# A change to a kernel

A Trainium2 kernel in Tile. Each change is traced through the code before it is run; then its result is given, and at the end why.

## The inputs

From the reference program:

~~~python
D_MODEL = 1024
BATCH = 1
SEQ = 512
DEPTH = 2
DEC_BATCH = 1
DEC_SEQ = 32
PAST_LEN = 512
CHUNK = 64
N_META = 16
D_MIX = D_MODEL
HD_ATT = 64
D_ATT = D_MIX // 2
H_ATT = D_ATT // HD_ATT
IDX_HEADS = 8
IDX_DIM = 64
TOPK_MAX = 256
HD_ML = 128
D_ML = D_MIX - D_ATT
H_ML = D_ML // HD_ML
CONV_W = 4
ROPE_THETA = 10000.0
Q_BLOCK = 16
EPS = 1e-6
SPLITS = (D_ATT, D_ATT, D_ATT, D_ATT, IDX_HEADS * IDX_DIM, IDX_DIM, IDX_HEADS,
          D_ML, D_ML, D_ML, D_ML, H_ML, H_ML)
D_IN = sum(SPLITS)
kernel_name = "hybrid_dsa_mlstm_stream_step"
_drawn_inputs = setup_inputs
def setup_inputs(seed: int = 0) -> dict:
    key = jax.random.key(seed)
    ks = jax.random.split(key, 24)
    nrm = jax.random.normal
    f32 = jnp.float32
    return {
        "x_prompt": nrm(ks[0], (BATCH, SEQ, D_MODEL), f32),
        "x_sample": nrm(ks[1], (DEC_BATCH, DEC_SEQ, D_MODEL), f32),
        "cache_k": nrm(ks[2], (DEPTH, DEC_BATCH, PAST_LEN, H_ATT, HD_ATT), f32),
        "cache_v": nrm(ks[3], (DEPTH, DEC_BATCH, PAST_LEN, H_ATT, HD_ATT), f32),
        "cache_kidx": nrm(ks[4], (DEPTH, DEC_BATCH, PAST_LEN, IDX_DIM), f32),
        "state_C": 0.5 * nrm(ks[5], (DEPTH, DEC_BATCH, H_ML, HD_ML, HD_ML), f32),
        "state_n": 0.5 * nrm(ks[6], (DEPTH, DEC_BATCH, H_ML, HD_ML), f32),
        "state_m": nrm(ks[7], (DEPTH, DEC_BATCH, H_ML), f32),
        "state_conv": nrm(ks[8], (DEPTH, DEC_BATCH, CONV_W - 1, D_ML), f32),
        "meta": nrm(ks[9], (N_META, D_MODEL), f32),
        "norm_g": 1.0 + 0.02 * nrm(ks[10], (DEPTH, D_MODEL), f32),
        "w_in": nrm(ks[11], (DEPTH, D_MODEL, D_IN), f32) * D_MODEL ** -0.5,
        "q_norm_g": 1.0 + 0.02 * nrm(ks[12], (DEPTH, HD_ATT), f32),
        "k_norm_g": 1.0 + 0.02 * nrm(ks[13], (DEPTH, HD_ATT), f32),
        "conv_w": nrm(ks[14], (DEPTH, CONV_W, D_ML), f32) * CONV_W ** -0.5,
        "conv_b": 0.02 * nrm(ks[15], (DEPTH, D_ML), f32),
        "wq_m": nrm(ks[16], (DEPTH, H_ML, HD_ML, HD_ML), f32) * HD_ML ** -0.5,
        "wk_m": nrm(ks[17], (DEPTH, H_ML, HD_ML, HD_ML), f32) * HD_ML ** -0.5,
        "b_igate": 0.1 * nrm(ks[18], (DEPTH, H_ML), f32),
        "b_fgate": jnp.linspace(3.0, 6.0, H_ML, dtype=f32)[None, :] + 0.1 * nrm(ks[19], (DEPTH, H_ML), f32),
        "head_norm_g": 1.0 + 0.02 * nrm(ks[20], (DEPTH, D_ML), f32),
        "skip": 1.0 + 0.02 * nrm(ks[21], (DEPTH, D_ML), f32),
        "w_out": nrm(ks[22], (DEPTH, D_MIX, D_MODEL), f32) * D_MIX ** -0.5,
    }
def setup_inputs(seed=0):
    import zlib
    import numpy as np
    out = dict(_drawn_inputs(seed))
    spreads = {}
    factors = {'state_n': 3.348, 'q_norm_g': 8.0, 'k_norm_g': 2.743, 'head_norm_g': 8.0, 'skip': 6.807}
    for name, (base, spread) in spreads.items():
        noise = np.random.default_rng([zlib.crc32(name.encode()), seed]).standard_normal(out[name].shape)
        drawn = base * np.exp(spread * noise) if base else spread * noise
        out[name] = jnp.asarray(drawn.astype(out[name].dtype))
    for name, factor in factors.items():
        out[name] = (out[name] * factor).astype(out[name].dtype)
    return out
~~~

## The kernel

This version passes the check below. Parts that the changes do not touch are left out, as marked.

~~~python
from contextlib import ExitStack
import numpy as np
import concourse.bacc as _bacc
import concourse.bass as bass
import concourse.tile as tile
from concourse import mybir
F32 = mybir.dt.float32
F32R = mybir.dt.float32r
BF = mybir.dt.bfloat16
I32 = mybir.dt.int32
AF = mybir.ActivationFunctionType
OP = mybir.AluOpType
P = 128
DEPTH = 2
DM = 1024
KT = DM // P
NTOK = 560
NS, NMETA, SEQ, PAST = 32, 16, 512, 512
EPS = 1e-6
NEG = -3.0e38
MASKED = -1.0e30
ROWS = [P, P, P, P, NS + NMETA]
COL = [48, 176, 304, 432, 0]
ORDER = [4, 0, 1, 2, 3]
HALVES = [(0, 304, [4, 0, 1]), (304, 560, [2, 3])]
SEGS = [(0, 32), (32, 48), (48, 176), (176, 304), (304, 432), (432, 560)]
NKEYS = [144, 272, 400, 528, 560]
XKEYS = [208, 336, 464, 560]
XROWS = [P, P, P, 96]
IDX_SCALE = 64 ** -0.5 * 8 ** -0.5
def _pieces():
    r = lambda a, b: np.arange(a, b)
    ps = [("KI", np.concatenate([r(2560, 2624), np.tile(r(4684, 4688), 8), r(4680, 4684), r(2624, 2632)]))]
    f = lambda n, o: [(f"{n}{i}", r(o + P * i, o + P * i + P)) for i in range(4)]
    qi, u, q, k, om, z, g = f("I", 2048), f("U", 2632), f("Q", 0), f("K", 512), f("O", 3656), f("Z", 4168), f("G", 1536)
    t = lambda n, o: [(f"{n}0", r(o, o + 256)), (f"{n}1", r(o + 256, o + 512))]
    ps = qi[:2] + ps + qi[2:] + u + t("M", 3144) + [k[0], q[0], k[1], q[1]] + t("V", 1024)
    return ps + om + [k[2], q[2]] + z + [k[3], q[3]] + g
PIECES = _pieces()
WIDTH = {n: len(c) for n, c in PIECES}
WIDTH.update({f"Y{i}": P for i in range(8)})
WORDER = [n for n, _ in PIECES] + [f"Y{i}" for i in range(8)]
WOFF = {}
_o = 0
for _n in WORDER:
    WOFF[_n] = _o
    _o += KT * WIDTH[_n]
WTOT = _o
BUFS = {'wraw': 3,
        'whi': 5,
        'wlo': 5,
        'tok': 11,
        'at': 11,
        'h': 16,
        'm2': 9,
        'fr': 2,
        'fx': 2,
        'lg': 4,
        'gt': 3,
        'pt': 2,
        'cnp': 2,
        'sm': 6,
        'smn': 8,
        'smk': 6,
        'sta': 3,
        'pmx': 2,
        'pmt': 3,
        'm8': 7,
        'qx': 2}
PR = [{'Q': 760000,
       'n': 375000,
       'I': 255000,
       'J': 383000,
       'R': 196000,
       'X': 309000,
       'N': 312000,
# ... lines 77 to 115 left out
SPARE = [(4, 7), (4, 6, 7)]
PSMODES = [{("pj",): 2, ("sc",): 2, ("tp",): 2, ("pv",): 2}, {("pj",): 2, ("sc", "tp", "pv"): 6},
           {("pj",): 3, ("sc", "tp", "pv"): 5}, {("pj",): 2, ("sc",): 2, ("tp", "pv"): 4},
           {("pj",): 2, ("sc", "pv"): 4, ("tp",): 2}, {("pj",): 3, ("sc", "pv"): 3, ("tp",): 2},
           {("pj", "sc", "tp", "pv"): 8}, {("pj",): 2, ("sc", "tp"): 4, ("pv",): 2}]
SHIFT = [{'S1': 17,
          'V0': 1,
# ... lines 123 to 217 left out
LAST = [3, 3]
OPT = {'mh0': 0,
# ... lines 220 to 370 left out
       'mn1': 0,
       'mr0': 0,
       'mr1': 0,
       'mw0': 1,
       'mw1': 1,
       'wK0': 0,
       'wK1': 1,
       'wQ0': 0,
       'wQ1': 1,
       'an0': 1,
       'an1': 1,
       'an00': 1,
       'an01': 2,
       'an10': 1,
       'an11': 1,
       'am0': 0,
       'am1': 2,
       'ap00': 0,
       'ap01': 1,
       'ap10': 0,
       'ap11': 0,
       'ao0': 0,
       'ao1': 1,
       'aq0': 0,
       'aq1': 0,
       'sp00': 1,
       'sp01': 2,
       'sq00': 0,
       'sq01': 0,
       'sp10': 1,
       'sp11': 0,
       'sq10': 1,
# ... lines 403 to 411 left out
STEPS = [
# ... lines 413 to 423 left out
def body(ctx, tc, nc, d):
    pool = ctx.enter_context(tc.tile_pool(name="sb", bufs=1))
    pp = ctx.enter_context(tc.tile_pool(name="ps", bufs=1, space=bass.MemoryType.PSUM))
    dr = ctx.enter_context(tc.tile_pool(name="dr", bufs=1, space=bass.MemoryType.DRAM))
    cnt = {}
    def T(tag, shape, dt=F32, name=None):
        tag = swap.get(tag, tag)
        cnt[tag] = cnt.get(tag, 0) + 1
        return pool.tile(shape, dt, tag=tag, bufs=BUFS.get(tag, 1), name=name or f"{tag}_{cnt[tag]}")
    def PS(tag, shape=(P, 512)):
        m = PSMODES[OPT["psm"]]
        tag = [t for t in m if tag in t][0]
        n = m[tag]
        tag = "".join(tag)
        cnt[tag] = cnt.get(tag, 0) + 1
        return pp.tile(list(shape), F32, tag=tag, bufs=n, name=f"{tag}_{cnt[tag]}")
    class prio:
        counters = {}
        def __init__(self, base):
            self.base = base
        def __enter__(self):
            self.saved = tc.cur_priority
            tc.cur_priority = prio.counters.get(self.base, self.base)
        def __exit__(self, *a):
            prio.counters[self.base] = tc.cur_priority
            tc.cur_priority = self.saved
            return False
    act, dve, gps, pe = nc.scalar, nc.vector, nc.gpsimd, nc.tensor
    def acopy(out, in_, scale=1.0):
        return act.activation(out, in_, AF.Copy, scale=scale)
    def E(site, l):
        return (dve, gps)[OPT[f"{site}{l}"]]
    def copy(site, l, out, in_, scale=1.0):
        o = OPT[f"{site}{l}"]
        if o == 0:
            return acopy(out, in_, scale)
        if isinstance(scale, float) and scale == 1.0:
            return (dve, gps)[o - 1].tensor_copy(out, in_)
        return (dve, gps)[o - 1].tensor_scalar(out, in_, scale, None, op0=OP.mult)
    def dma(out, in_):
        return nc.sync.dma_start(out, in_)
    def dap(t, off, ap):
        return bass.AP(tensor=t.tensor, offset=t.offset + off, ap=ap)
    def V4(t, n=P):
        return t[:, :4 * n].rearrange("p (h e) -> p h e", h=4)
    wtiles = {}
    H, HY, HC = {}, {}, {}
    swap, off = {}, [0]
    def load_piece(l, name, base=1000):
        w = WIDTH[name]
        kk = 512 // w
        his, los = [], []
        with prio(l * 1000000 + base):
            for q in range(KT // kk):
                cut = lambda t: t[:, :kk * w].rearrange("p (k e) -> p k e", k=kk)
                raw, hi, lo = cut(T("wraw", [P, 512])), cut(T("whi", [P, 512], F32R)), cut(T("wlo", [P, 512], F32R))
                dma(raw, dap(d["w"], l * P * WTOT + WOFF[name] + q * kk * w, [[WTOT, P], [w, kk], [1, w]]))
                copy("wh" + name[0], l, hi, raw)
                o = OPT[f"wl{name[0]}{l}"]
                (gps if o == 2 or (o == 1 and q % 2) else dve).tensor_tensor(lo, raw, hi.bitcast(F32), op=OP.subtract)
                his.append(hi)
                los.append(lo)
        wtiles[l, name] = his, los, kk
    def mm_tok(l, name, j, dst, rc):
        his, los, kk = wtiles[l, name]
        R, c0 = ROWS[j], COL[j]
        ps = PS("pj")
        with prio(l * 1000000 + PR[l][name[0]] + off[0]):
            for k in range(KT):
                wh, wl = his[k // kk][:, k % kk], los[k // kk][:, k % kk]
                first, last = k == 0, k == KT - 1
                if j == 4:
                    hc = HC[l][:, k]
                    pair = [(ps[:112, :256], hc, wh), (ps[:48, :256], hc[:, 0:48], wl)]
                    pair = pair if first else pair[::-1]
                    for i, (o, h, w) in enumerate(pair):
                        pe.matmul(o, h, w, start=(first and i == 0), stop=(last and i == 1))
                    continue
                hh, hl = (t[:, c0:c0 + R] for t in H[k])
                pe.matmul(ps[:R, :256], hh, wh, start=first, stop=False)
                pe.matmul(ps[:R, :256], hh, wl, start=False, stop=False)
                pe.matmul(ps[:R, :256], hl, wh, start=False, stop=last)
        with prio(l * 1000000 + PR[l]["D"]):
            cut = lambda t: t if len(dst.shape) == 2 else t.rearrange("p (h e) -> p h e", h=dst.shape[1])
            if j == 4:
                acopy(dst, cut(ps[64:112, :256]))
                dve.tensor_tensor(dst, dst, cut(ps[:48, :256]), op=OP.add)
                gps.tensor_scalar(dst, dst, rc[:48, 4:5], None, op0=OP.mult)
            else:
                acopy(dst, cut(ps[:R, :256]), rc[:R, j:j + 1])
    def mm_feat(l, *names, flip=False, tags=("pj",)):
        outs = [[PS(t)[:WIDTH[n], :c1 - c0] for c0, c1, _ in HALVES] for n, t in zip(names, tags)]
        for i in range(2):
# ... lines 517 to 528 left out
    def pair_split(site, l, src, hi, lo):
        copy(f"{site}a", l, hi, src)
        E(f"{site}b", l).tensor_tensor(lo, src, hi.bitcast(F32), op=OP.subtract)
    def stack_split(site, l, src, dst):
        for s in range(2):
            own, oth = slice(64 * s, 64 * s + 64), slice(64 - 64 * s, 128 - 64 * s)
            copy(f"{site}a{s}", l, dst[s][own], src[own])
            E(f"{site}b{s}", l).tensor_tensor(dst[s][oth], src[own], dst[s][own].bitcast(F32), op=OP.subtract)
    def dup_split(site, l, src, hi, lo, c0):
        for s in range(2):
            own, oth = slice(64 * s, 64 * s + 64), slice(64 - 64 * s, 128 - 64 * s)
            copy(f"{site}a{s}", l, hi[s][own], src[own])
            E(f"{site}b{s}", l).tensor_tensor(lo[s][own], src[own], hi[s][own].bitcast(F32), op=OP.subtract)
            for t in (hi[s], lo[s]):
                dma(t[oth, c0:].bitcast(F32), t[own, c0:].bitcast(F32))
    def rsqrt(v, n, tag, eng):
        R = v.shape[0]
# ... lines 546 to 560 left out
    def rope(site, l, v, n):
        rot = T("fx", [P, NTOK])[:32 * n]
        for b in range(n):
            o = b ^ 1
            dma(rot[32 * b:32 * b + 32], v[32 * o:32 * o + 32])
        E(f"r{site}a", l).tensor_tensor(rot, rot, sinT[:32 * n], op=OP.mult)
        E(f"r{site}b", l).tensor_tensor(v, v, cosT[:32 * n], op=OP.mult)
        E(f"r{site}c", l).tensor_tensor(v, v, rot, op=OP.add)
    scratch = dr.tile([DEPTH, 2, 4, NTOK], F32, name="scratch")
    xscr = dr.tile([KT, P, NTOK], F32, name="xscr")
    kscr = dr.tile([DEPTH, 4, 10, P], F32, name="kscr")
    hmscr = dr.tile([DEPTH, 4, P, NTOK], F32, name="hmscr")
    c2scr = dr.tile([DEPTH, 4, P, NTOK], F32, name="c2scr")
# ... lines 574 to 596 left out
        ps = PS("tp")
# ... lines 598 to 603 left out
        for c0, c1, js in HALVES:
# ... lines 605 to 610 left out
    def layer(l, x_in, sums):
        B = l * 1000000
# ... lines 613 to 630 left out
        def proj_i(p):
            qraw[p] = T("tok", [P, NTOK])
            for ps, (c0, c1, _) in zip(mm_feat(l, f"I{p}"), HALVES):
                with prio(B + PR[l]["D"]):
                    copy("ie", l, qraw[p][:, c0:c1], ps)
# ... lines 636 to 655 left out
        with prio(B + PR[l]["J"]):
# ... lines 657 to 684 left out
            for g in range(2):
                dve.tensor_scalar(wsel[:, g], blk4, psw[:, 48 + g:49 + g], None, op0=OP.mult)
            qs = T("at", [P, NTOK], F32R)
        score = [T(f"score{x}", [P, (208, 336, NTOK, NTOK)[x]])[:, :XKEYS[x]] for x in range(4)]
        last = {}
        def index_pair(p):
            qt = [T("at", [P, NTOK], F32R) for _ in range(2)]
            qx = T("qx", [P, P], F32R)
            if p == 0:
                last[0] = T("wk", [P, NTOK])
            with prio(B + PR[l]["R"] + off[0]):
                rope("I", l, qraw[p], 4)
                stack_split("si", l, qraw[p], qt)
                for s in range(2):
                    o = 64 * p + 32 * s
                    gps.tensor_copy(qs[:, o:o + 32], qt[s][:, 0:32])
                    copy("qx", l, qx[:, 64 * s:64 * s + 64], qt[s][:, 496:560])
            with prio(B + PR[l]["X"] + off[0]):
                for x in (3, 0, 1, 2):
                    S = min(XKEYS[x], 528)
                    heads = 1 if x == 3 else 2
                    r = [T("lg", [P, NTOK]) for _ in range(heads)]
                    c = 112 + P * x
                    for a, b in [(0, S)] if S <= 512 else [(0, S // 2), (S // 2, S)]:
                        n = max(b - a, 256)
                        for s in range(heads):
                            q = qx if x == 3 else qt[s][:, c:c + P]
                            ps = PS("pv" if s else "sc")
                            for t in range(2):
                                pe.matmul(ps[:, :n], q, kip[t][:, 32 + a:32 + a + n], start=(t == 0), stop=(t == 1))
                            if OPT[f"xr{x}{s}{l}"]:
                                dve.tensor_scalar(r[s][:, a:b], ps[:, :b - a], IDX_SCALE, 0.0, op0=OP.mult, op1=OP.max)
                            else:
                                act.activation(r[s][:, a:b], ps[:, :b - a], AF.Relu, scale=IDX_SCALE)
                    for s in range(heads):
                        w = wx[:, x, p:p + 1] if x == 3 else wx[:, x, 2 * p + s:2 * p + s + 1]
# ... lines 721 to 725 left out
                if p == 3:
                    o = score[3][0:64, 0:528]
                    acopy(o, last[0][64:128, 0:528])
                    E("xs", l).tensor_tensor(o, o, last[0][0:64, 0:528], op=OP.add)
        def index_sample():
            with prio(B + PR[l]["N"] + off[0]):
                r = [T("lg", [P, NTOK]) for _ in range(2)]
                for a, b in ((0, 280), (280, 560)):
                    for g in range(2):
                        ps = PS("pv" if g else "sc")
                        for t in range(2):
                            pe.matmul(ps[:, :280], qs[:, P * g:P * g + P], kis[t][:, a:b], start=(t == 0), stop=(t == 1))
                        act.activation(r[g][:, a:b], ps[:, :280], AF.Relu, scale=IDX_SCALE)
                    ps = PS("tp")
                    for g in range(2):
                        pe.matmul(ps[:32, :280], wsel[:, g], r[g][:, a:b], start=(g == 0), stop=(g == 1))
                    acopy(score[3][64:96, a:b], ps[:32, :280])
        qz = [T(f"qz{i}", [P, P], F32R) for i in range(2)]
        mb = [T(f"mb{j}", [P, NKEYS[j]], BF) for j in range(5)]
        with prio(B + 500000):
            gps.memset(mb[0][0:64, 0:80], 0.0)
            for o in (32, 96):
                gps.memset(mb[4][o:o + 32], 0.0)
                gps.memset(mb[4][o:o + 16], MASKED)
                gps.memset(mb[4][o:o + 16, 32:48], 0.0)
            for t in qz:
                gps.memset(t.bitcast(F32), 0.0)
            for j in range(4):
                gps.memset(mb[j][0:64, NKEYS[j] - 64:NKEYS[j]], MASKED)
        def top(x):
            with prio(B + PR[l]["T"] + off[0]):
                R, S = XROWS[x], XKEYS[x]
                if x == 3:
                    gps.memset(score[3][0:64, 528:560], NEG)
                else:
                    gps.memset(score[x][0:64, S - 64:S], NEG)
                wk = T("wk", [P, NTOK])
                src = score[x][:R]
                for _ in range(16):
                    m8 = T("m8", [P, 8])
                    dve.max(m8[:R], src)
                    dve.match_replace(out=wk[:R, :S], in_to_replace=m8[:R], in_values=src, imm_value=NEG)
                    src = wk[:R, :S]
                if x == 3:
                    m8 = T("m8", [P, 8])
                    dve.max(m8[64:96], wk[64:96, :S])
                    dve.match_replace(out=wk[64:96, :S], in_to_replace=m8[64:96], in_values=wk[64:96, :S],
                                      imm_value=NEG)
                parts = [(x, 64, 0, 64, 0, 0, NKEYS[x])]
                if x < 3:
                    parts.append((x + 1, 0, 64, 64, 0, 0, S))
                else:
                    parts += [(4, 0, 64, 32, 0, 528, 32), (4, 0, 64, 32, 32, 0, 16), (4, 0, 64, 32, 48, 16, 512)]
                    parts += [(4, 64, *t[2:]) for t in parts[1:]]
                for jj, o0, i0, m, co, ci, n in parts:
                    o = mb[jj][o0:o0 + m, co:co + n]
                    dve.tensor_tensor(o, wk[i0:i0 + m, ci:ci + n], score[x][i0:i0 + m, ci:ci + n], op=OP.is_equal)
                    acopy(o, o, MASKED)
        ta, te = T("ta", [P, 5, 4]), T("te", [P, 5, 2, 4])
        def gates():
            with prio(B + PR[l]["E"] + off[0]):
                ga = T("m2", [P, NTOK])[0:4]
                dve.scalar_tensor_tensor(ga, lf, -1.0, lf, op0=OP.mult, op1=OP.max)
                act.activation(ga, ga, AF.Exp, scale=-1.0)
                act.activation(ga, ga, AF.Ln, bias=1.0)
                dve.scalar_tensor_tensor(lf, lf, 0.0, ga, op0=OP.min, op1=OP.subtract)
                bcum, mt = T("m2", [P, NTOK])[0:4], T("m2", [P, NTOK])[0:4]
                for a, b in SEGS:
                    dve.tensor_tensor_scan(bcum[:, a:b], lf[:, a:b], lf[:, a:b], 0.0, op0=OP.add, op1=OP.min)
                dve.tensor_tensor_scan(mt[:, 0:32], lf[:, 0:32], ig[:, 0:32], smi, op0=OP.add, op1=OP.max)
                dve.tensor_tensor_scan(mt[:, 32:560], lf[:, 32:560], ig[:, 32:560], 0.0, op0=OP.add, op1=OP.max)
                dma(d["sample_m"][l], mt[:, 31:32])
                dma(d["prompt_m"][l], mt[:, 559:560])
                qt = T("lg", [P, NTOK])
                gps.memset(qt, 0.0)
                dve.tensor_tensor(qt[0:4], ig, bcum, op=OP.subtract)
# ... lines 802 to 809 left out
                dve.tensor_scalar(qt[64:68], mt, -1.0, None, op0=OP.mult)
                act.activation(ib, ib, AF.Exp)
                dve.memset(ib[:, 32:48], 0.0)
                dma(scratch[l, 1], ib)
                for js in ((4,), (0, 1, 2, 3)):
                    R, n = ROWS[js[0]], len(js)
                    ps = V4(PS("tp"))
                    for i, j in enumerate(js):
                        pe.transpose(ps[:R, i, :], qt[:, COL[j]:COL[j] + R], ident)
                    dve.tensor_copy(ta[:R, js[0]:js[0] + n], ps[:R, 0:n, 0:4])
                    act.activation(te[:R, js[0]:js[0] + n],
                                   ps[:R, 0:n, 32:96].rearrange("p a (b c) -> p a b c", c=32)[:, :, :, 0:4], AF.Exp)
        c2 = T("ca", [P, 4, NTOK])
        def conv(m):
            load_piece(l, f"U{m}")
            with prio(B + PR[l]["U"] + off[0]):
# ... lines 826 to 829 left out
                with prio(B + PR[l]["D"]):
                    acopy(u[:, 3:35], ps[:, 0:32])
                    acopy(u[:, 38:310], ps[:, 32:304])
                    acopy(u[:, 310:566], ps1)
                gps.tensor_tensor(u[:, 3:35], u[:, 3:35], rrow[:, 0:32], op=OP.mult)
                E("us", l).tensor_tensor(u[:, 38:566], u[:, 38:566], rrow[:, 32:560], op=OP.mult)
# ... lines 836 to 853 left out
        def proj_m(c):
            load_piece(l, f"M{c}")
            for j in ORDER:
                if c == 0:
                    v1[j] = T("v4" if j == 4 else "tok", [P, NTOK])[:, :516].rearrange("p (h e) -> p h e", e=129)
                    gps.memset(v1[j][:, :, 128:129], 1.0)
                mm_tok(l, f"M{c}", j, v1[j][:ROWS[j], 2 * c:2 * c + 2, 0:128], rc)
# ... lines 861 to 867 left out
            E("mb", l).tensor_tensor(bb[:R], bb[:R], mask, op=OP.add)
# ... lines 869 to 894 left out
        def ml_mid(j, cn, ei, qm, kw, pm):
            R = ROWS[j]
# ... lines 897 to 955 left out
        qq, kk, ks = {}, {}, {}
        ssq = T("ssq", [P, 4, 5, 2])
        def qk(n, p):
# ... lines 959 to 962 left out
            with prio(B + PR[l]["K"] + off[0]):
# ... lines 964 to 971 left out
                nprio = prio(B + PR[l]["n"] + off[0])
                nprio.__enter__()
                ss = T("smk", [P, 40])[:, :10]
                r10 = rc[:, :, None].to_broadcast([P, 5, 2])
                js = lambda t: t.rearrange("p (j s) -> p j s", s=2)
                dve.scalar_tensor_tensor(js(ss), js(ps[:, :10]), 1.0 / 64, r10, op0=OP.mult, op1=OP.mult)
                gps.tensor_tensor(js(ss), js(ss), r10, op=OP.mult)
# ... lines 979 to 981 left out
                if n == "Q":
                    gps.tensor_scalar(ssq[:, p].rearrange("p a b -> p (a b)"), rs, 0.125, None, op0=OP.mult)
                nprio.__exit__()
                if n == "Q":
                    qq[p] = [[T("at", [P, NTOK], F32R) for _ in range(2)] for _ in range(2)]
                    dup_split("sQ", l, raw, *qq[p], 48)
                    return
                ps = PS("tp")
                pe.matmul(ps[:10, :P], rs, ident, start=True, stop=True)
                rows, rb = T("rows", [10, P]), T("fx", [P, NTOK])
                copy("kr", l, rows, ps[:10, :P])
                dma(kscr[l, p], rows)
                off1 = (4 * l + p) * 10 * P
                for s in range(2):
                    o = slice(64 * s, 64 * s + 64)
                    dma(rb[o, 48:560].rearrange("p (j t) -> p j t", t=P),
                        dap(kscr, off1 + s * P, [[0, 64], [2 * P, 4], [1, P]]))
                    dma(rb[o, 0:48], dap(kscr, off1 + (8 + s) * P, [[0, 64], [1, 48]]))
                E("km", l).tensor_tensor(raw, raw, rb, op=OP.mult)
                dma(d["k_out"][l, p], raw)
                kk[p] = [T("at", [P, NTOK], F32R) for _ in range(2)]
                stack_split("sk", l, raw, kk[p])
                ck = T("fx", [P, NTOK])[:, :512]
                dma(ck, d["ckT"][l, p])
                ks[p] = [T("at", [P, NTOK], F32R) for _ in range(2)]
                pair_split("sc", l, ck, *[t[:, 48:560] for t in ks[p]])
                for s in range(2):
                    own, oth = slice(64 * s, 64 * s + 64), slice(64 - 64 * s, 128 - 64 * s)
                    copy("kc", l, ks[p][0][own, 0:48], kk[p][s][own, 0:48])
                    copy("kc", l, ks[p][1][own, 0:48], kk[p][s][oth, 0:48])
        fr, nums, state = {}, {}, {}
        def front(j):
            with prio(B + PR[l]["F"] + off[0]):
                fr[j] = ml_front(j)
        def mid(j):
            with prio(B + PR[l]["C"] + off[0]):
                nums[j], state[0] = ml_mid(j, state.get(0), *fr.pop(j))
        def back(j):
            with prio(B + PR[l]["B"] + off[0]):
                ml_back(j, nums.pop(j))
        vt = {}
        attn = T("ca", [P, 4, NTOK])
        def proj_v(c):
            load_piece(l, f"V{c}")
            for j in ORDER:
                if c == 0:
                    vt[j] = T("v4" if j == 4 else "tok", [P, NTOK])[:, :512]
                    if j == 4:
                        gps.memset(vt[4][64:128], 0.0)
                mm_tok(l, f"V{c}", j, vt[j][:ROWS[j], 256 * c:256 * c + 256], rc)
            if c == 1:
                with prio(B + PR[l]["V"] + off[0]):
                    cut = lambda t, s: t.rearrange("p (a s e) -> p s a e", a=4, s=2)[:, s]
                    for s in range(2):
                        acopy(cut(vt[4][64 + 32 * s:80 + 32 * s], s), cut(vt[4][32:48], s))
                    for j in ORDER:
                        dma(d["v_out"][l, COL[j]:COL[j] + ROWS[j]], vt[j][:ROWS[j]])
        def attend_last(p):
            S = NTOK
            with prio(B + PR[l]["A"] + off[0]):
                cv = V4(T("cc", [P, 516]))
                dma(cv, d["cv"][l].rearrange("(b p) e -> p b e", p=P)[:, :, p * P:p * P + P])
                for z, q in zip(qz, qq[p]):
                    for s in range(2):
                        o = slice(64 * s, 64 * s + 64)
                        copy("qc", l, z[o, 64 * s:64 * s + 48], q[s][o, 0:48])
                lg, st = T("lg", [P, NTOK]), T("sta", [P, 8])
                for i, (a, b) in enumerate(((0, 280), (280, 560))):
                    ps = PS("sc")
                    for n, (x, y) in enumerate(((0, 0), (0, 1), (1, 0))):
                        pe.matmul(ps[:, :280], qz[x], ks[p][y][:, a:b], start=(n == 0), stop=(n == 2))
                    dve.tensor_tensor_reduce(out=lg[:, a:b], in0=ps[:, :280], in1=mb[4][:, a:b], scale=1.0, scalar=NEG,
                                             op0=OP.add, op1=OP.max, accum_out=st[:, i:i + 1])
                qs = st[:, 5:6]
                for s in range(2):
                    gps.tensor_copy(st[64 * s:64 * s + 64, 5:6], ssq[0:64, p, 4, s:s + 1])
                dve.tensor_tensor(st[:, 0:1], st[:, 0:1], st[:, 1:2], op=OP.max)
                dve.scalar_tensor_tensor(st[:, 2:3], st[:, 0:1], -1.0, qs, op0=OP.mult, op1=OP.mult)
                act.activation(lg, lg, AF.Exp, bias=st[:, 2:3], scale=qs, accum_out=st[:, 3:4])
                dve.reciprocal(st[:, 4:5], st[:, 3:4])
                copy("an", l, lg, lg, st[:, 4:5])
                ps, pl = PS("tp"), PS("tp")
                for i in range(4):
                    pe.transpose(ps[:, i * P:i * P + P], lg[:, 48 + i * P:48 + (i + 1) * P], ident)
                pe.transpose(pl[:48, 0:P], lg[:, 0:48], ident)
                pt, ptl = T("pt", [P, 512]), T("pmt", [112, P])
                copy("ap0", l, pt, ps)
                copy("aq", l, ptl[:48], pl[:48, 0:P])
                pv = PS("pv")
                for i in range(5):
                    for s in range(2):
                        o, q = pv[64 * s:64 * s + 64, 0:48], 64 * s
                        if i < 4:
                            pe.matmul(o, cv[:, i, q:q + 64], pt[:, i * P + q:i * P + q + 48], start=(i == 0), stop=False)
                        else:
                            pe.matmul(o, vt[4][:48, p * P + q:p * P + q + 64], ptl[:48, q:q + 48], start=False, stop=True)
                copy("ao", l, attn[:, p, 0:48], pv[:, 0:48])
        def attend(p, j):
            if j == 4:
                return attend_last(p)
            with prio(B + PR[l]["A"] + off[0]):
                R, S, c0 = ROWS[j], NKEYS[j], COL[j]
                segs = [(0, S)] if S <= 512 else [(0, S // 2), (S // 2, S)]
                lgs = [T("lg", [P, NTOK]) for _ in range(2)]
                sts = [T("sta", [P, 8]) for _ in range(2)]
                for i, (a, b) in enumerate(segs):
                    n = max(b - a, 256)
                    for s in range(2):
                        ps = PS("sc")
                        for t in range(2):
                            pe.matmul(ps[:R, :n], qq[p][t][s][:, c0:c0 + R], kk[p][s][:, 32 + a:32 + a + n],
                                      start=(t == 0), stop=(t == 1))
                        dve.tensor_tensor_reduce(out=lgs[s][:R, a:b], in0=ps[:R, :b - a], in1=mb[j][:R, a:b],
                                                 scale=1.0, scalar=NEG, op0=OP.add, op1=OP.max,
                                                 accum_out=sts[s][:R, i:i + 1])
                for s in range(2):
                    st, lg = sts[s], lgs[s]
                    mx = st[:R, 0:1]
                    if len(segs) == 2:
                        dve.tensor_tensor(mx, mx, st[:R, 1:2], op=OP.max)
                    qs = ssq[:R, p, j, s:s + 1]
                    dve.scalar_tensor_tensor(st[:R, 2:3], mx, -1.0, qs, op0=OP.mult, op1=OP.mult)
                    act.activation(lg[:R, :S], lg[:R, :S], AF.Exp, bias=st[:R, 2:3], scale=qs,
                                   accum_out=st[:R, 3:4])
                    dve.reciprocal(st[:R, 4:5], st[:R, 3:4])
                pv = PS("pv")
                o = [pv[64 * s:64 * s + 64, 0:R] for s in range(2)]
                pts = []
                pmx = T("pmx", [P, 112])
                gps.memset(pmx, 0.0)
                for s in range(2):
                    lg, ri = lgs[s], sts[s][:, 4:5]
                    copy("am", l, pmx[:, 64 + 32 * s:80 + 32 * s], lg[:, 0:16], ri)
                    copy(f"an{s}", l, lg[:, 16:S], lg[:, 16:S], ri)
                    ps = PS("tp")
                    for i in range(j + 1):
                        pe.transpose(ps[:, i * P:(i + 1) * P], lg[:, 16 + i * P:16 + (i + 1) * P], ident)
                    pt = T("pt", [P, 512])
                    copy(f"ap{s}", l, pt[:, 0:(j + 1) * P], ps[:, 0:(j + 1) * P])
                    pts.append(pt)
                ps = PS("tp")
                pe.transpose(ps[:112, :P], pmx, ident)
                pmt = T("pmt", [112, P])
                copy("aq", l, pmt, ps[:112, :P])
                for i in range(j + 1):
                    for s in range(2):
                        hs = slice(64 * (2 * p + s), 64 * (2 * p + s) + 64)
                        pe.matmul(o[s], vt[i][:, hs], pts[s][:, i * P:(i + 1) * P], start=(i == 0), stop=False)
                pe.matmul(pv[:, 0:R], vt[4][64:112, p * P:p * P + P], pmt[64:112], start=False, stop=True)
                copy("ao", l, attn[:, p, c0:c0 + R], pv[:, 0:R])
        hmx, nxt = {}, {}
        def gate_o(m):
            load_piece(l, f"O{m}")
            with prio(B + PR[l]["O"] + off[0]):
                t = T("gt", [P, 566])
                for ps, (c0, c1, _) in zip(mm_feat(l, f"O{m}"), HALVES):
                    with prio(B + PR[l]["D"]):
                        dve.tensor_tensor(t[:, c0:c1], ps, rrow[:, c0:c1], op=OP.mult)
                        act.activation(t[:, c0:c1], t[:, c0:c1], AF.Tanh, scale=0.5)
                c2r = T("gt", [P, 566])[:, :NTOK]
                dma(c2r, c2scr[l, m])
                t = t[:, :NTOK]
                hm = T("m2", [P, NTOK])
                dma(hm, hmscr[l, m])
                hmx[m] = hm
                dve.scalar_tensor_tensor(t, t, 1.0, hm, op0=OP.add, op1=OP.mult)
                dve.scalar_tensor_tensor(hm, c2r, sml[:, 24 + m:25 + m], t, op0=OP.mult, op1=OP.add)
        def cuts(m):
            return [(0, NTOK)] if m != LAST[l] else [c[:2] for c in HALVES]
        def gate_z(n, m):
            load_piece(l, f"{n}{m}")
            with prio(B + PR[l][n] + off[0]):
                t, z = T("gt", [P, 566])[:, :NTOK], T("gt", [P, 566])[:, :NTOK]
                for ps, (c0, c1, _) in zip(mm_feat(l, f"{n}{m}"), HALVES):
                    with prio(B + PR[l]["D"]):
                        dve.tensor_tensor(z[:, c0:c1], ps, rrow[:, c0:c1], op=OP.mult)
                        act.activation(t[:, c0:c1], z[:, c0:c1], AF.Tanh, scale=0.5)
                v = hmx[m] if n == "Z" else attn[:, m]
                for c0, c1 in cuts(m if n == "G" else m + 4):
                    tc_, vc = t[:, c0:c1], v[:, c0:c1]
                    dve.scalar_tensor_tensor(tc_, tc_, 1.0, z[:, c0:c1], op0=OP.add, op1=OP.mult)
                    dve.scalar_tensor_tensor(vc, vc, 0.25 if n == "Z" else 0.5, tc_, op0=OP.mult, op1=OP.mult)
        def split(m):
            with prio(B + PR[l]["S"] + off[0]):
                v = attn[:, m] if m < 4 else hmx[m - 4]
                HY[m] = tuple(T("m2", [P, NTOK], F32R) for _ in range(2)) if m in SPARE[l] else H[m]
                for c0, c1 in cuts(m):
                    hh, hl = (t[:, c0:c1] for t in HY[m])
                    copy(f"sp{m // 4}", l, hh, v[:, c0:c1])
                    E(f"sq{m // 4}", l).tensor_tensor(hl, v[:, c0:c1], hh.bitcast(F32), op=OP.subtract)
        def out(m):
            if m == 0 and l + 1 < DEPTH:
                nxt["sums"] = T("fx", [P, NTOK])
                for k in range(KT):
                    t = "at" if k < 5 else "tok"
                    H[l + 1, k] = T(t, [P, NTOK], F32R), T(t, [P, NTOK], F32R)
            if m == 1:
                return
            ms = (0, 1) if m == 0 else (m,)
            for m in ms:
                load_piece(l, f"Y{m}")
            dst = d["y_out"] if l == DEPTH - 1 else xscr
            with prio(B + PR[l]["Y"] + off[0]):
                outs = mm_feat(l, *(f"Y{m}" for m in ms), flip=True, tags=("pj", "pv"))
                for m, out in zip(ms, outs if len(ms) > 1 else [outs]):
                    y, xr = T("m2", [P, NTOK]), T("fr", [P, NTOK])
                    dma(xr, x_in[m])
# ... lines 1189 to 1194 left out
        FIXED = dict(N=index_sample, E=gates)
# ... lines 1196 to 1212 left out
    ident = T("ident", [P, P])
# ... lines 1214 to 1219 left out
        for i, (c0, c1, _) in enumerate(HALVES):
# ... lines 1221 to 1231 left out
        for c0, c1, _ in HALVES:
# ... lines 1233 to 1260 left out
    same = (i[:, None] < 32) == (i[None, :] < 32)
    causal4 = np.where(same & (i[:, None] <= i[None, :]), 0.0, MASKED).astype(np.float32)
    return dict(ident=np.eye(P, dtype=np.float32), causal=causal, causal4=causal4, rcos=rcos, rsin=rsin, blk=blk,
                blk4=blk4)
def _layout(i):
# ... lines 1266 to 1272 left out
    pair = lambda a: np.tile(a, (1, 2))[:, :, None]
# ... lines 1274 to 1281 left out
        cv=f["cache_v"][:, 0].reshape(DEPTH, PAST, 512),
# ... lines 1283 to 1293 left out
OUTS = dict(y_out=(KT, P, NTOK), k_out=(DEPTH, 4, P, NTOK), v_out=(DEPTH, NTOK, 512), kidx_out=(DEPTH, 64, NTOK),
# ... lines 1295 to 1297 left out
    def state(n):
        cn = o[n + "_cn"]
        return (cn[:, :, :, :P].transpose(0, 2, 1, 3)[:, None], cn[:, :, :, P].transpose(0, 2, 1)[:, None],
                o[n + "_m"].reshape(DEPTH, 1, 4), o[n + "_conv"].transpose(0, 3, 2, 1).reshape(DEPTH, 1, 3, 512))
# ... lines 1302 to 1304 left out
    def kv(s):
        t = k[:, s].shape[1]
        return k[:, s].reshape(DEPTH, 1, t, 8, 64), v[:, s].reshape(DEPTH, 1, t, 8, 64), ki[:, s].reshape(DEPTH, 1, t, 64)
    r = (y[NS + NMETA:][None], y[:NS][None], *kv(slice(NS, NTOK)), *state("prompt"), *kv(slice(0, NS)), *state("sample"))
    return tuple(np.ascontiguousarray(a) for a in r)
def kernel(**inputs):
    arrays = _layout(inputs)
    nc = _bacc.Bacc("TRN2", target_bir_lowering=False, num_devices=1)
    d = {n: nc.dram_tensor(n, a.shape, mybir.dt.from_np(a.dtype), kind="ExternalInput").ap() for n, a in arrays.items()}
    for n, s in OUTS.items():
        d[n] = nc.dram_tensor(n, s, F32, kind="ExternalOutput").ap()
# ... lines 1316 to 1323 left out
~~~

## The check

Each version is built for the chip and then run in the instruction-level simulator with its race detector on. The run must end, and the outputs must be finite and agree with the reference within bounds. A version can fail by a data race, a semaphore race, a deadlock, NaN or inf, wrong values, a read of memory that it has not written, or a refusal by the build. The simulator fills memory that was never written with NaN and refuses most reads of bytes that still belong to an earlier tile. Tile gives a tile its slot at its first write; tiles of one tag take their slots in the order in which the code first writes them, while other ready work may be reordered; a deadlock over slots is found when the kernel is built.

## Change 1, to the kernel above

~~~diff
--- before.py
+++ after.py
@@ -50,21 +50,20 @@
         'whi': 5,
         'wlo': 5,
         'tok': 11,
-        'at': 11,
+        'at': 9,
         'h': 16,
         'm2': 9,
         'fr': 2,
         'fx': 2,
         'lg': 4,
         'gt': 3,
-        'pt': 2,
+        'pt': 4,
+        'rib': 1,
         'cnp': 2,
         'sm': 6,
         'smn': 8,
         'smk': 6,
         'sta': 3,
-        'pmx': 2,
-        'pmt': 3,
         'm8': 7,
         'qx': 2}
 PR = [{'Q': 760000,
@@ -377,20 +376,10 @@
        'wK1': 1,
        'wQ0': 0,
        'wQ1': 1,
-       'an0': 1,
-       'an1': 1,
-       'an00': 1,
-       'an01': 2,
-       'an10': 1,
-       'an11': 1,
-       'am0': 0,
-       'am1': 2,
        'ap00': 0,
        'ap01': 1,
        'ap10': 0,
        'ap11': 0,
-       'ao0': 0,
-       'ao1': 1,
        'aq0': 0,
        'aq1': 0,
        'sp00': 1,
@@ -437,6 +426,15 @@
         tag = "".join(tag)
         cnt[tag] = cnt.get(tag, 0) + 1
         return pp.tile(list(shape), F32, tag=tag, bufs=n, name=f"{tag}_{cnt[tag]}")
+    class glue:
+        count = 0
+        def __enter__(self):
+            self.saved = tc.cur_priority
+            tc.cur_priority = glue.count - 10000000
+        def __exit__(self, *a):
+            glue.count = tc.cur_priority + 10000000
+            tc.cur_priority = self.saved
+            return False
     class prio:
         counters = {}
         def __init__(self, base):
@@ -1027,13 +1025,13 @@
                 if c == 0:
                     vt[j] = T("v4" if j == 4 else "tok", [P, NTOK])[:, :512]
                     if j == 4:
-                        gps.memset(vt[4][64:128], 0.0)
+                        gps.memset(vt[4], 0.0)
+                        vt["m"] = T("wk", [P, NTOK])[:, :512]
+                        gps.memset(vt["m"], 0.0)
                 mm_tok(l, f"V{c}", j, vt[j][:ROWS[j], 256 * c:256 * c + 256], rc)
             if c == 1:
                 with prio(B + PR[l]["V"] + off[0]):
-                    cut = lambda t, s: t.rearrange("p (a s e) -> p s a e", a=4, s=2)[:, s]
-                    for s in range(2):
-                        acopy(cut(vt[4][64 + 32 * s:80 + 32 * s], s), cut(vt[4][32:48], s))
+                    acopy(vt["m"][0:16], vt[4][32:48])
                     for j in ORDER:
                         dma(d["v_out"][l, COL[j]:COL[j] + ROWS[j]], vt[j][:ROWS[j]])
         def attend_last(p):
@@ -1045,7 +1043,7 @@
                     for s in range(2):
                         o = slice(64 * s, 64 * s + 64)
                         copy("qc", l, z[o, 64 * s:64 * s + 48], q[s][o, 0:48])
-                lg, st = T("lg", [P, NTOK]), T("sta", [P, 8])
+                lg, st = T("lg", [P, NTOK]), T("sta", [P, 16])
                 for i, (a, b) in enumerate(((0, 280), (280, 560))):
                     ps = PS("sc")
                     for n, (x, y) in enumerate(((0, 0), (0, 1), (1, 0))):
@@ -1059,23 +1057,30 @@
                 dve.scalar_tensor_tensor(st[:, 2:3], st[:, 0:1], -1.0, qs, op0=OP.mult, op1=OP.mult)
                 act.activation(lg, lg, AF.Exp, bias=st[:, 2:3], scale=qs, accum_out=st[:, 3:4])
                 dve.reciprocal(st[:, 4:5], st[:, 3:4])
-                copy("an", l, lg, lg, st[:, 4:5])
                 ps, pl = PS("tp"), PS("tp")
                 for i in range(4):
                     pe.transpose(ps[:, i * P:i * P + P], lg[:, 48 + i * P:48 + (i + 1) * P], ident)
-                pe.transpose(pl[:48, 0:P], lg[:, 0:48], ident)
-                pt, ptl = T("pt", [P, 512]), T("pmt", [112, P])
+                pe.transpose(pl[:, 0:P], lg[:, 0:P], ident)
+                pe.transpose(pl[:, P:2 * P], st[:, 4:5].to_broadcast([P, P]), ident)
+                pt, ptl = T("pt", [P, 512]), T("pt", [P, 512])
                 copy("ap0", l, pt, ps)
-                copy("aq", l, ptl[:48], pl[:48, 0:P])
+                copy("aq", l, ptl[:, 0:2 * P], pl[:, 0:2 * P])
                 pv = PS("pv")
-                for i in range(5):
-                    for s in range(2):
-                        o, q = pv[64 * s:64 * s + 64, 0:48], 64 * s
-                        if i < 4:
-                            pe.matmul(o, cv[:, i, q:q + 64], pt[:, i * P + q:i * P + q + 48], start=(i == 0), stop=False)
-                        else:
-                            pe.matmul(o, vt[4][:48, p * P + q:p * P + q + 64], ptl[:48, q:q + 48], start=False, stop=True)
-                copy("ao", l, attn[:, p, 0:48], pv[:, 0:48])
+                def value(i, s):
+                    o, q = pv[64 * s:64 * s + 64, 0:48], 64 * s
+                    if i < 0:
+                        pe.matmul(o, vt[4][:, p * P + q:p * P + q + 64], ptl[:, q:q + 48], start=True, stop=False)
+                    else:
+                        pe.matmul(o, cv[:, i, q:q + 64], pt[:, i * P + q:i * P + q + 48], start=False, stop=(i == 3))
+                value(-1, 0)
+                with glue():
+                    value(-1, 1)
+                    for i in range(4):
+                        value(i, 0)
+                        value(i, 1)
+                for s in range(2):
+                    o = slice(64 * s, 64 * s + 64)
+                    dve.tensor_tensor(attn[o, p, 0:48], pv[o, 0:48], ptl[o, P + 64 * s:P + 64 * s + 48], op=OP.mult)
         def attend(p, j):
             if j == 4:
                 return attend_last(p)
@@ -1083,7 +1088,7 @@
                 R, S, c0 = ROWS[j], NKEYS[j], COL[j]
                 segs = [(0, S)] if S <= 512 else [(0, S // 2), (S // 2, S)]
                 lgs = [T("lg", [P, NTOK]) for _ in range(2)]
-                sts = [T("sta", [P, 8]) for _ in range(2)]
+                st = T("sta", [P, 16])
                 for i, (a, b) in enumerate(segs):
                     n = max(b - a, 256)
                     for s in range(2):
@@ -1093,42 +1098,43 @@
                                       start=(t == 0), stop=(t == 1))
                         dve.tensor_tensor_reduce(out=lgs[s][:R, a:b], in0=ps[:R, :b - a], in1=mb[j][:R, a:b],
                                                  scale=1.0, scalar=NEG, op0=OP.add, op1=OP.max,
-                                                 accum_out=sts[s][:R, i:i + 1])
+                                                 accum_out=st[:R, 2 * i + s:2 * i + s + 1])
+                mx, nb, den, ri = (st[:R, c:c + 2] for c in (0, 4, 6, 8))
+                if len(segs) == 2:
+                    dve.tensor_tensor(mx, mx, st[:R, 2:4], op=OP.max)
+                dve.scalar_tensor_tensor(nb, mx, -1.0, ssq[:R, p, j], op0=OP.mult, op1=OP.mult)
                 for s in range(2):
-                    st, lg = sts[s], lgs[s]
-                    mx = st[:R, 0:1]
-                    if len(segs) == 2:
-                        dve.tensor_tensor(mx, mx, st[:R, 1:2], op=OP.max)
-                    qs = ssq[:R, p, j, s:s + 1]
-                    dve.scalar_tensor_tensor(st[:R, 2:3], mx, -1.0, qs, op0=OP.mult, op1=OP.mult)
-                    act.activation(lg[:R, :S], lg[:R, :S], AF.Exp, bias=st[:R, 2:3], scale=qs,
-                                   accum_out=st[:R, 3:4])
-                    dve.reciprocal(st[:R, 4:5], st[:R, 3:4])
+                    act.activation(lgs[s][:R, :S], lgs[s][:R, :S], AF.Exp, bias=nb[:, s:s + 1],
+                                   scale=ssq[:R, p, j, s:s + 1], accum_out=den[:, s:s + 1])
                 pv = PS("pv")
-                o = [pv[64 * s:64 * s + 64, 0:R] for s in range(2)]
                 pts = []
-                pmx = T("pmx", [P, 112])
-                gps.memset(pmx, 0.0)
                 for s in range(2):
-                    lg, ri = lgs[s], sts[s][:, 4:5]
-                    copy("am", l, pmx[:, 64 + 32 * s:80 + 32 * s], lg[:, 0:16], ri)
-                    copy(f"an{s}", l, lg[:, 16:S], lg[:, 16:S], ri)
                     ps = PS("tp")
                     for i in range(j + 1):
-                        pe.transpose(ps[:, i * P:(i + 1) * P], lg[:, 16 + i * P:16 + (i + 1) * P], ident)
-                    pt = T("pt", [P, 512])
-                    copy(f"ap{s}", l, pt[:, 0:(j + 1) * P], ps[:, 0:(j + 1) * P])
-                    pts.append(pt)
+                        pe.transpose(ps[:, i * P:(i + 1) * P], lgs[s][:, 16 + i * P:16 + (i + 1) * P], ident)
+                    t = T("pt", [P, 512])
+                    copy(f"ap{s}", l, t[:, 0:(j + 1) * P], ps[:, 0:(j + 1) * P])
+                    pts.append(t)
+                dve.reciprocal(ri, den)
+                rib = T("rib", [P, P])
+                dve.tensor_copy(rib.rearrange("p (s e) -> p s e", s=2), ri[:, :, None].to_broadcast([P, 2, 64]))
                 ps = PS("tp")
-                pe.transpose(ps[:112, :P], pmx, ident)
-                pmt = T("pmt", [112, P])
-                copy("aq", l, pmt, ps[:112, :P])
-                for i in range(j + 1):
-                    for s in range(2):
-                        hs = slice(64 * (2 * p + s), 64 * (2 * p + s) + 64)
-                        pe.matmul(o[s], vt[i][:, hs], pts[s][:, i * P:(i + 1) * P], start=(i == 0), stop=False)
-                pe.matmul(pv[:, 0:R], vt[4][64:112, p * P:p * P + P], pmt[64:112], start=False, stop=True)
-                copy("ao", l, attn[:, p, c0:c0 + R], pv[:, 0:R])
+                for s in range(2):
+                    pe.transpose(ps[:, s * P:(s + 1) * P], lgs[s][:, 0:P], ident)
+                pe.transpose(ps[:, 2 * P:3 * P], rib, ident)
+                pm = T("pt", [P, 512])
+                copy("aq", l, pm[:, 0:3 * P], ps[:, 0:3 * P])
+                def value(i, s):
+                    hs = slice(64 * (2 * p + s), 64 * (2 * p + s) + 64)
+                    v, pr = (vt["m"], pm[:, s * P:(s + 1) * P]) if i < 0 else (vt[i], pts[s][:, i * P:(i + 1) * P])
+                    pe.matmul(pv[64 * s:64 * s + 64, 0:R], v[:, hs], pr, start=(i < 0), stop=(i == j))
+                value(-1, 0)
+                with glue():
+                    value(-1, 1)
+                    for i in range(j + 1):
+                        value(i, 0)
+                        value(i, 1)
+                dve.tensor_tensor(attn[:, p, c0:c0 + R], pv[:, 0:R], pm[:, 2 * P:3 * P], op=OP.mult)
         hmx, nxt = {}, {}
         def gate_o(m):
             load_piece(l, f"O{m}")
~~~

### Trace

1. Hunks in order.
- BUFS: `at` 11→9, `pt` 2→4, new `rib` 1; `pmx` and `pmt` are dropped.
- OPT: the `an*`, `am*` and `ao*` keys are removed.
- New class `glue`: it sets a priority near -10000000.
- `proj_v`: `vt[4]` is zeroed whole; `vt["m"]` is new on tag `wk`; the two spread copies become one copy of 16 rows.
- `attend_last`: `st` has 16 columns; `lg` is no longer normalised; a transposed reciprocal goes into `pl[:, P:2*P]`; `ptl` moves to tag `pt`; the meta/sample matmul comes first; the result is multiplied out of PSUM.
- `attend`: one `st` for two heads; `rib` and `pm` are new; meta keys go through `vt["m"]`; the final product replaces the copy.

2. Space. `at` loses 2 × 2240 = 4480 bytes per partition, `pmx` 2 × 448 = 896, `pmt` 3 × 512 = 1536. `pt` gains 2 × 2048 = 4096, `rib` 512, and `sta` at most a few dozen bytes per slot. The total shrinks by roughly 2 KB, so space is not a concern.

3. Removed keys: does a printed line still look one up? `copy("an", ...)`, `copy(f"an{s}", ...)`, `copy("am", ...)` and `copy("ao", ...)` are all deleted in the same diff. `ap00` to `ap11` and `aq0`, `aq1` stay, and `copy("ap0", l, ...)` and `copy(f"ap{s}", ...)` find them. The printed lookups resolve.

4. `glue`. The first entry sets -10000000; exit stores the advanced count; `saved` restores the outer value. It moves only priorities, and dependencies of the matmuls on `pm`, `pts` and `vt` remain. In `attend`, `value(-1, 0)` starts partitions 0–63 of `pv` and `value(-1, 1)` starts 64–127. The Trainium skill's PSUM page says `first_mm` clears the bank only over the 32-partition quadrants written, so the second start leaves the first head's bits alone. Each head ends with `stop=(i == j)`. The accumulation is sound.

5. `attend` columns. For i=0, s=0,1 the maxima go to columns 0, 1; for i=1 to 2, 3. `nb` is 4:6, `den` 6:8, `ri` 8:10, all inside 16. With j=0, S=144 there is one segment, and `mx` reads only columns 0 and 1. With j=3, S=528, two segments fill 0 to 3 before `st[:R, 2:4]` is read. `ssq[:R, p, j]` is [128, 2], matching `nb`.

6. Are all bytes of `lgs[s][:, 0:P]` written? The smallest S is 144, which exceeds 128, and R is 128 for j below 4. The value transposes end at 16+(j+1)·128, which is 144, 272, 400, 528 = NKEYS[j]. Rows 16 to 127 of `pm` carry weights of ordinary keys, but `vt["m"]` was zeroed and only rows 0:16 were filled from `vt[4][32:48]`, so these contribute zero.

7. Normalisation. `rib[q, 64s+e]` is `ri[q, s]`; its transpose sits in `pm[:, 256:384]` as [64s+e, q], the layout of `pv`. The product has one PSUM input and one SBUF input, which VectorE may take. For `attend_last`, `ptl[64s+e, 128+64s+c]` is the reciprocal of row 64s+c, since the broadcast operand has identical columns. `vt[4]` rows 48 to 127 are zero through the wider memset, which precedes `mm_tok`. The scale matches the old one algebraically.

8. `pt` slots. One `attend` writes pts[0], pts[1], pm; `attend_last` writes `pt`, `ptl`. Four slots hold three live tiles; the following call's second tile waits for matmuls that depend on nothing later. No cycle comes from `pt`, and `rib` with one slot is freed by its transpose.

9. `vt["m"]` on `wk`, which has one slot by `BUFS.get(tag, 1)`. It is held until the last `attend` of the layer. If some `top(x)` is written after `proj_v(0)`, its `wk` would wait for attention that needs that same mask. The order is in STEPS, so this stays open and carries no weight alone.

10. `at` with nine slots: who holds the most at once? A pair p takes four for `qq[p]`, two for `kk[p]`, two for `ks[p]`: eight, which fits in nine. `index_pair` takes two at a time beside one `qs`. These fit.

11. Another user of `at` is in `out`: `t = "at" if k < 5 else "tok"` followed by `H[l + 1, k] = T(t, [P, NTOK], F32R), T(t, [P, NTOK], F32R)`. For k = 0, 1, 2, 3, 4 that is two tiles each, ten `at` tiles, against nine slots. The passing version had eleven. The remaining three k take six of eleven `tok` slots, untouched.

12. Can one of the ten be freed before the tenth is first written? Slots are given at first write, so the first nine could be filled with hi and lo of four values of k and one tile of the fifth. Their readers are the next layer's projections: `hh, hl = (t[:, c0:c0 + R] for t in H[k])` inside `for k in range(KT)`. Every `mm_tok` of layer 1 runs k=0 to 7 over both tiles, and the early hi and lo tiles are read by all of them, up to the V and M pieces and beyond. The first of these chains already needs k=4's second tile. Thus release of any of the nine needs a projection that reads the tenth, and the tenth needs a release.

13. Could `swap` send this tag elsewhere? It starts as `{}`, and its mutations are in left-out lines. During layer 0 `h` still holds that layer's sixteen H tiles, and `split` writes H[m] for all but the SPARE indices before `out` reads them, so no other pool evidently offers ten places. The writes of H[1, k] themselves are also left out, but the allocation line states the ten tiles, and the old eleven agrees with them being taken from `at`.

14. Weighing. The arithmetic of the attention rewrite holds up. The slot count does not: ten long-lived tiles of one tag share nine slots, and the wait closes on itself on every schedule. That would be found as a slot cycle when the kernel is built, ahead of any value. The `wk` question of step 9 could only add a failure of the same kind. The forecast is a deadlock.

Verdict before the run: it deadlocks (chance of passing: 8 in 100).

### Result

The version deadlocked.

~~~text
DeadlockException: Deadlock detected!
Tile v4_4_8670 (needed by I-8671, InstMemset from kernel.py::1028) is waiting for a slot of tag 'v4' of pool 'sb' (bufs=1); all of that tag's slots are held by v4_3_7452.
Tile cc_7_9335 (needed by I-9336, InstDMACopy from kernel.py::462) is waiting for a slot of tag 'cc' of pool 'sb' (bufs=1); all of that tag's slots are held by cc_6_6152.
Tile at_55_5491 (needed by I-5888, InstTensorScalarPtr from kernel.py::580) is waiting for a slot of tag 'at' of pool 'sb' (bufs=9); all of that tag's slots are held by at_46_5482, at_47_5483, at_48_5484, at_49_5485, at_50_5486, at_51_5487, at_52_5488, at_53_5489, at_54_5490.
Tile whi_97_6193 (needed by I-6196, InstActivation from kernel.py::451) is waiting for a slot of tag 'whi' of pool 'sb' (bufs=5); all of that tag's slots are held by whi_92_6163, whi_93_6169, whi_94_6175, whi_95_6181, whi_96_6187.
Tile pj_95_6274 (needed by I-6276, InstMatmult from kernel.py::523) is waiting for a slot of tag 'pj' of pool 'ps' (bufs=2); all of that tag's slots are held by pj_93_6221, pj_94_6222.
Tile wraw_100_6210 (needed by I-6213, InstDMACopy from kernel.py::462) is waiting for a slot of tag 'wraw' of pool 'sb' (bufs=3); all of that tag's slots are held by wraw_97_6192, wraw_98_6198, wraw_99_6204.
If the tiles on a line above must be live at the same time, raise bufs= for their tag or give some of them another tag.
  line 1322, in kernel: with tile.TileContext(nc, schedule_with_timeline_sim=True) as tc:
~~~

## Trying a fix

Steps 11 and 12 found it: at_46_5482 to at_54_5490 fill the nine `at` slots, and at_55_5491, the second tile of k=4, waits for a tenth. The other lines are likely work queued behind it. Ten slots cost 2240 bytes, which dropping the third `sta` slot helps pay for.

~~~diff
--- before.py
+++ after.py
@@ -51,5 +51,5 @@
         'wlo': 5,
         'tok': 11,
-        'at': 9,
+        'at': 10,
         'h': 16,
         'm2': 9,
@@ -64,5 +64,5 @@
         'smn': 8,
         'smk': 6,
-        'sta': 3,
+        'sta': 2,
         'm8': 7,
         'qx': 2}
~~~

Ten `at` slots hold both tiles of k=0 to 4. Against the passing version, `at`, `pmx` and `pmt` free 4672 bytes, `pt` and `rib` take 4608, and two 64-byte `sta` slots replace three of 32, so the total falls by 32 bytes. Each attention call now takes one `sta` tile, so two suffice. What remains is `vt["m"]` on the single `wk` slot in layer 1, whose order against `top` is not printed, and any left-out need of an eleventh `at` slot. Chance of passing: 71 in 100.

The patched version deadlocked.

~~~text
DeadlockException: Deadlock detected!
Tile wk_11_9228 (needed by I-9231, InstMatchReplace from kernel.py::765) is waiting for a slot of tag 'wk' of pool 'sb' (bufs=1); all of that tag's slots are held by wk_10_8672.
Tile sc_107_9505 (needed by I-9506, InstMatmult from kernel.py::1097) is waiting for a slot of tag 'sc' of pool 'ps' (bufs=2); all of that tag's slots are held by sc_105_9387, sc_106_9391.
Tile cc_9_10486 (needed by I-10487, InstDMACopy from kernel.py::462) is waiting for a slot of tag 'cc' of pool 'sb' (bufs=1); all of that tag's slots are held by cc_8_9560.
[cut]
~~~

### A second try, on top of the first

The first fault is gone: no `at` line is left, and tiles past layer 1's `v4_4` are reached. A hidden one, left open in step 9, shows. By its number wk_10_8672 is likely `vt["m"]`, made right after v4_4_8670 and I-8671. It holds the one `wk` slot until the last `attend`. I-9231 is the `match_replace` of a later `top`, whose wk_11_9228 needs that slot, while its masks are needed by attention. The `sc` and `cc` lines are likely queued behind; the rest is cut. The change set this off with `T("wk", [P, NTOK])`. The mask values need a home without another slot: `vt[4]` is already held nearly as long, and its rows 64 to 79 are zero and free. Both readers then need zero weights opposite the other's rows, keeping the 128-row matmuls.

~~~diff
--- before.py
+++ after.py
@@ -1027,10 +1027,8 @@
                     if j == 4:
                         gps.memset(vt[4], 0.0)
-                        vt["m"] = T("wk", [P, NTOK])[:, :512]
-                        gps.memset(vt["m"], 0.0)
                 mm_tok(l, f"V{c}", j, vt[j][:ROWS[j], 256 * c:256 * c + 256], rc)
             if c == 1:
                 with prio(B + PR[l]["V"] + off[0]):
-                    acopy(vt["m"][0:16], vt[4][32:48])
+                    acopy(vt[4][64:80], vt[4][32:48])
                     for j in ORDER:
                         dma(d["v_out"][l, COL[j]:COL[j] + ROWS[j]], vt[j][:ROWS[j]])
@@ -1066,4 +1064,5 @@
                 copy("ap0", l, pt, ps)
                 copy("aq", l, ptl[:, 0:2 * P], pl[:, 0:2 * P])
+                gps.memset(ptl[64:128, 0:P], 0.0)
                 pv = PS("pv")
                 def value(i, s):
@@ -1124,8 +1123,10 @@
                 pe.transpose(ps[:, 2 * P:3 * P], rib, ident)
                 pm = T("pt", [P, 512])
-                copy("aq", l, pm[:, 0:3 * P], ps[:, 0:3 * P])
+                copy("aq", l, pm[64:128, 0:2 * P], ps[0:64, 0:2 * P])
+                copy("aq", l, pm[:, 2 * P:3 * P], ps[:, 2 * P:3 * P])
+                gps.memset(pm[0:64, 0:2 * P], 0.0)
                 def value(i, s):
                     hs = slice(64 * (2 * p + s), 64 * (2 * p + s) + 64)
-                    v, pr = (vt["m"], pm[:, s * P:(s + 1) * P]) if i < 0 else (vt[i], pts[s][:, i * P:(i + 1) * P])
+                    v, pr = (vt[4], pm[:, s * P:(s + 1) * P]) if i < 0 else (vt[i], pts[s][:, i * P:(i + 1) * P])
                     pe.matmul(pv[64 * s:64 * s + 64, 0:R], v[:, hs], pr, start=(i < 0), stop=(i == j))
                 value(-1, 0)
~~~

`wk` returns to its former users. In `attend`, weights of keys 0 to 15 meet the meta values at rows 64 to 79; rows 0 to 63 have zero weights, and rows 80 to 127 zero values. In `attend_last`, zero weights cover the copied rows. Space is unchanged. The risks are a mistake in these partition shifts, or another fault that the deadlocks hid, such as the broadcast transpose; both seem smaller than the chance of a clean run. Chance of passing: 80 in 100.

The patched version passed the check.

The run confirms that ten `at` slots and meta values kept in `vt[4]` let the kernel build and agree with the reference; the patched version was not run on a chip. The patch cures both faults for the check. It gives up the separate `vt["m"]` tile and the single `aq` copy, and adds memsets. No run tested `'sta': 2` alone. That the `sc` and `cc` lines were only queued remains a guess. The second message is printed only in part, so it does not itself show that no `at` line is left; the clean build with ten `at` slots does. What the second try calls "the mask values" are the meta tokens' values: `vt["m"]` was filled from `vt[4][32:48]`, and the masks lie in `mb`.

## Why change 1 failed

The rule is this: a tile takes its slot at its first write, and the slot frees only after the tile's readers finish. A group that several accumulations, one after another, each read whole, as layer 1's projections do here, needs a slot for each of its tiles, because the last reader of any tile comes after an accumulation that reads them all. Eleven `at` slots met that need before the change.

A second rule decides the fault that the first one hid. A tile that lives through a whole phase must not sit in a single slot that work feeding that phase still needs. Before the change, `wk` held working copies for the index scores and for `top`, and the meta values lay in `vt[4]`, on tag `v4`. Meta values kept on `wk` until the last `attend` shut out a `top` that comes after it in the order of first writes, while `attend` reads the masks which that `top` writes. More `at` slots could not help there; taking the meta values off `wk` did.

On a chip. The build stops while the instructions are being ordered, so no program exists and nothing reaches a chip.

The trace in hindsight. The forecast was right, and its deciding steps 11 and 12 hold on the count: ten tiles against nine slots.

Step 12 overstates one detail: "Every `mm_tok` of layer 1 runs k=0 to 7 over both tiles". At j = 4 the code reads `HC[l][:, k]`; the other four j read `H[k]`. The conclusion survives.

Step 9 left the `wk` question open. The second run settled it: with ten `at` slots the build still deadlocked, now over `wk`, and the patched version, which keeps the meta values in `vt[4]`, passed. Steps 9, 12 and 13 leaned on left-out lines: STEPS, the changes to `swap`, and the writes of the new H tiles. The first message settles that those tiles do take `at`.

To carry over. When a change lowers the slot count of a tag, count the tiles of that tag in every user, including loops far from the edited code. Where a single reader needs all of a group before any can be released, the count must cover the whole group. When a change puts a long-lived tile on a tag with one slot, check that no later user of that tag feeds the readers that would release it.
